# A change to a kernel

A Trainium2 kernel in raw Bass. Each change is traced through the code before it is run; then its result is given, and at the end why.

## The inputs

From the reference program:

~~~python
D_MODEL = 2048
BATCH = 1
SEQ = 256
DEPTH = 2
POOL_WIDTH = D_MODEL // 2
POOL_WINDOWS = (2, 4, 8, 16)
POOL_GROUP = POOL_WIDTH // len(POOL_WINDOWS)
HEAD_DIM = 128
N_HEADS = (D_MODEL - POOL_WIDTH) // HEAD_DIM
N_KV = 2
GROUP_SIZE = N_HEADS // N_KV
ATT_WIDTH = N_HEADS * HEAD_DIM
KV_WIDTH = N_KV * HEAD_DIM
CMP_LEN = 32
CMP_STRIDE = 16
SLC_LEN = 64
SLC_TOPK = 16
WIN = 512
Q_BLOCK = 128
SLC_Q_CHUNK = 32
D_FF = -(-8 * D_MODEL // (3 * 256)) * 256
IN_COLS = POOL_WIDTH + ATT_WIDTH + 6 * KV_WIDTH + 3 * N_HEADS
NORM_EPS = 1e-6
NEG_INF = -1e30
FORCE_BONUS = 1e3
kernel_name = "hymba_pool_nsa_alibi_adaln_block"
_drawn_inputs = setup_inputs
def setup_inputs(seed: int = 0) -> dict:
    key = jax.random.key(seed)
    ks = jax.random.split(key, 17)
    f32 = jnp.float32
    nrm = lambda k, shape, s: jax.random.normal(k, shape, f32) * s
    L = DEPTH
    return {
        "x": nrm(ks[0], (BATCH, SEQ, D_MODEL), 1.0),
        "c": nrm(ks[1], (BATCH, D_MODEL), 1.0),
        "w_ada": nrm(ks[2], (L, D_MODEL, 6 * D_MODEL), 0.5 * D_MODEL ** -0.5),
        "b_ada": nrm(ks[3], (L, 6 * D_MODEL), 0.02),
        "norm_g": 1.0 + nrm(ks[4], (L, 2, D_MODEL), 0.05),
        "w_in": nrm(ks[5], (L, D_MODEL, IN_COLS), D_MODEL ** -0.5),
        "q_gain": 1.0 + nrm(ks[6], (L, HEAD_DIM), 0.05),
        "k_gain": 1.0 + nrm(ks[7], (L, 3, HEAD_DIM), 0.05),
        "pe_cmp": nrm(ks[8], (L, 2, CMP_LEN, HEAD_DIM), 0.5),
        "w_cmp1": nrm(ks[9], (L, 2, CMP_LEN * HEAD_DIM, HEAD_DIM), (CMP_LEN * HEAD_DIM) ** -0.5),
        "w_cmp2": nrm(ks[10], (L, 2, HEAD_DIM, HEAD_DIM), HEAD_DIM ** -0.5),
        "w_pool": nrm(ks[11], (L, len(POOL_WINDOWS), POOL_GROUP, POOL_GROUP), POOL_GROUP ** -0.5),
        "pool_scale": 1.0 + nrm(ks[12], (L, POOL_WIDTH), 0.05),
        "w_out": nrm(ks[13], (L, D_MODEL, D_MODEL), D_MODEL ** -0.5),
        "w_gate_up": nrm(ks[14], (L, D_MODEL, 2 * D_FF), D_MODEL ** -0.5),
        "w_down": nrm(ks[15], (L, D_FF, D_MODEL), D_FF ** -0.5),
    }
def setup_inputs(seed=0):
    import zlib
    import numpy as np
    out = dict(_drawn_inputs(seed))
    spreads = {}
    factors = {'q_gain': 8.0, 'k_gain': 8.0, 'pool_scale': 4.175}
    for name, (base, spread) in spreads.items():
        noise = np.random.default_rng([zlib.crc32(name.encode()), seed]).standard_normal(out[name].shape)
        drawn = base * np.exp(spread * noise) if base else spread * noise
        out[name] = __import__('jax').numpy.asarray(drawn.astype(out[name].dtype))
    for name, factor in factors.items():
        out[name] = (out[name] * factor).astype(out[name].dtype)
    return out
~~~

## The kernel

This version passes the check below. Parts that the changes do not touch are left out, as marked.

~~~python
from collections import namedtuple
from contextlib import ExitStack
import numpy as np
import concourse.bass as bass
from concourse import mybir
ALU = mybir.AluOpType
ACT = mybir.ActivationFunctionType
F32 = mybir.dt.float32
F32R = mybir.dt.float32r
I32 = mybir.dt.int32
X = mybir.AxisListType.X
P = 128
D, T, DEPTH = 2048, 256, 2
TOKS = T // P
KT = D // P
# ... lines 16 to 29 left out
T_U0, T_POOL, T_PASS2, T_MLP = 26, (32, 37), 44, 52
# ... lines 31 to 33 left out
PART_KT = 12
PARTS = 3
LAST_KT = FF // P - PARTS * PART_KT
PART_UP, LAST_UP = PART_KT // 2, LAST_KT // 2
PART_G, LAST_G = PART_KT // 4, LAST_KT // 4
PART_TILES = 4 * PART_UP + 4 * PART_G
LAST_TILES = 4 * LAST_UP + 4 * LAST_G
TILES = T_MLP + PARTS * PART_TILES + LAST_TILES
assert TILES % 4 == 0 and PART_TILES % 4 == 0 and FF % (2 * FCH) == 0
def half_of(t):
    return 2 * (t - sum(d < t for d in DIRECT))
# ... lines 45 to 51 stand in the diff
C_KV, C_Q, C_U, C_PASS1, C_PASS2, C_MLP = 0, 2, 4, 6, 10, 14
PART_CHUNKS = PART_UP + 4
CHUNKS = C_MLP + PARTS * PART_CHUNKS + LAST_UP + 4
assert CHUNKS % 2 == 0 and PART_CHUNKS % 2 == 0
STEP_PERIODS = (25, 26, 27, 28, 29, 30, 31, 33, 34, 35, 36, 38, 39, 40, 41, 42, 43, 44)
NSTEP = 16
# ... lines 58 to 64 stand in the diff
    return [m // 4 - 1] if m % 4 == 0 and 1 <= m // 4 <= ups else []
def turned_at(o, ups, m):
# ... lines 67 to 69 left out
S_USE = ordered(
    [(0, 0, "kv"), (13, 0, "logits"), (15, MID, "gates turned"), (28, MID, "q 1")]
    + [(STEP_PERIODS[n], SIDE, f"scores {n}") for n in range(NSTEP)]
    + [(STEP_PERIODS[4 * u + 4], MID, f"cmp probs {u}") for u in range(4)]
    + [(POOLED_AT[i], MID, f"pooled {i}") for i in range(4)])
# ... lines 75 to 81 stand in the diff
       (28, MID, "q 1")]
    + [(STEP_PERIODS[n + 1], SIDE, f"probs {n}") for n in range(NSTEP)]
    + [(MIX_AT[i], MID, f"mix {i}") for i in range(4)]
# ... lines 85 to 93 left out
SH1, SC1, G1, SH2, SC2, G2 = range(6)
AdaGroup = namedtuple("AdaGroup", "layer vec first n")
AdaHalf = namedtuple("AdaHalf", "layer vec f a group place")
ADA_K = D // 2
ADA_RING, ADA_SLOTS = 3, 15
# ... lines 99 to 107 left out
def ada_order():
    return [AdaHalf(g.layer, g.vec, g.first + f, a, i, a * g.n + f)
            for i, g in enumerate(ADA_GROUPS) for a in range(2) for f in range(g.n)]
ADA_GROUPS = ada_groups()
ADA = ada_order()
GROUP = 8
# ... lines 114 to 122 stand in the diff
    stages = [(0, ROOM[0], 12), (0, {t: 2 for t in range(T_MLP + 7, mlp)}, 4),
              (0, {t: 1 + ((t - mlp) % 3 == 2) for t in range(mlp, TILES)}, 16),
              (1, ROOM[1], 4), (1, {t: 2 for t in range(T_MLP + 7, mlp)}, 4)]
    sums, q = {}, FIRST_HALVES
    for layer, room, groups in stages:
# ... lines 128 to 132 left out
            q += n
        assert q == end, "no room"
# ... lines 135 to 145 stand in the diff
    turn, of = 0, None
    rings = {q: ada_ring(layer, t) for (layer, t), qs in ADA_SUMS.items() for q in qs}
    for q in range(len(ADA)):
        if q < FIRST_HALVES:
# ... lines 150 to 155 left out
        n, before = last.get(s, (0, None))
# ... lines 157 to 162 left out
ADA_SLOT = ada_slots()
ADA_NEXT = {before: q for q, (_, _, before) in enumerate(ADA_SLOT)}
X_PIECES = [q for q, (s, _, _) in enumerate(ADA_SLOT) if s >= FIRST_SLOTS]
X_NEW, X_LAST = X_PIECES[:4], X_PIECES[-1]
# ... lines 167 to 170 left out
GATE_GROUPS = [g for g in ADA_GROUPS if g.vec in (G1, G2)]
# ... lines 172 to 175 left out
K_ID, K_ONE, K_DIST, K_CMP, K_SEEN = 0, 128, 256, 512, 512 + 2 * 8 * NC
# ... lines 177 to 196 left out
def pool_matrices():
    out = np.zeros((P, len(POOL_WINDOWS), 3 * P), np.float32)
    t = np.arange(T)
    for i, w in enumerate(POOL_WINDOWS):
        count = np.minimum(t + 1, w)
# ... lines 202 to 206 left out
class Place:
    def __init__(self):
        self.layer = self.part = None
    def value(self, n, per_layer, per_part=0):
        if self.part is not None and per_part:
            n = self.part * per_part + n
        if self.layer is not None:
            n = self.layer * per_layer + n
        return n
class Count:
    def __init__(self, sem, per_layer, per_part=0, start=0):
        self.sem, self.per_layer, self.per_part, self.start = sem, per_layer, per_part, start
    def at(self, here, n):
        return here.value(n + self.start, self.per_layer, self.per_part)
# ... lines 221 to 227 stand in the diff
            return ctx.enter_context(nc.sbuf_tensor(name, shape, dt))
        def count(name, per_layer=0, per_part=0, start=0):
            return Count(ctx.enter_context(nc.semaphore(name)), per_layer, per_part, start)
# ... lines 231 to 237 left out
        cond = sb("cond", [P, D])
        gate = sb("gate", [P, D])
        cv, nv = sb("cv", [P, CV_N]), sb("nv", [P, NV_N])
        mod = sb("mod", [P, 4, KT])
        half_sum, gate_col = sb("half_sum", [P, GROUP]), sb("gate_col", [P, KT])
        k_sb = sb("k_sb", [P, K_N])
        bufa = sb("bufa", [P, 2, 512])
        bufb = sb("bufb", [P, 2, 512])
        uc = sb("uc", [P, 1024])
# ... lines 247 to 249 left out
        pT = sb("pT", [P, 2, 512])
        pooledT = sb("pooledT", [P, 2, T])
# ... lines 252 to 270 left out
        ident = k_sb[:, K_ID:K_ID + P]
        ones = k_sb[:, K_ONE:K_ONE + P]
        gate_w = [part[:].rearrange("p k t -> p (k t)")[:, 0:24 * KT] for part in (a_hi, a_lo)]
        ps = [ctx.enter_context(nc.psum_tensor(f"ps{b}", [P, 512], F32)) for b in range(8)]
        a_uses, b_uses = A_MLP + PARTS * 3 + 2, B_MLP + PARTS * 3 + 2
        bank_s = Bank(ps[4], count("s_full", len(S_USE)), count("s_free", len(S_USE), 0, 1))
        bank_m = Bank(ps[7], count("m_full", len(M_USE)), count("m_free", len(M_USE), 0, 1))
# ... lines 278 to 292 left out
        rs_ready, norm_staged = count("rs_ready", 2), count("norm_staged", 16)
        norm_hi, h_ready = count("norm_hi", 16), count("h_ready", 16)
        x_updated = count("x_updated", 16 + 8 * PARTS + 8, 8)
        squared = count("squared", 16, 0, 8)
# ... lines 297 to 304 stand in the diff
        exped, fac_ready, p_ready = count("exped", NSTEP), count("fac_ready", NSTEP), count("p_ready", NSTEP)
        cmp_biased, cmp_exped, cmp_ready = count("cmp_biased", 2), count("cmp_exped", 2), count("cmp_ready", 2)
        mix_hi, heads_hi = count("mix_hi", 4), count("heads_hi", 4)
        dve_step = count("dve_step")
        stored = count("stored")
        def chunk_bank(c, tok):
# ... lines 311 to 318 stand in the diff
            return u, g, q, g * REP + n % REP, (q + 1) * P
        block = ctx.enter_context(nc.Block())
        @block.sync
        def _(sp):
            sp.dma_start(nv[:], vec_all).then_inc(nv_landed.sem, 16)
            sp.dma_start(x[:].rearrange("p q d -> p (q d)"), x_turned).then_inc(turned_landed.sem, 16)
            sp.dma_start(k_sb[:], const).then_inc(first_landed.sem, 16)
            flat = stream.rearrange("l t p c -> (l t) p c")
            def load(n):
                s, cols = n % 4, tile_cols(n % TILES)
                if n in RAW_AFTER:
                    sp.wait_ge(ada_summed.sem, RAW_AFTER[n])
                if 4 <= n < 4 + T_Q0[0]:
                    sp.wait_ge(gemm_done.sem, gemm_done.start + 4 * (n - 3))
# ... lines 333 to 338 stand in the diff
                for t in range(TILES):
                    if t not in DIRECT and layer * TILES + t + 4 < DEPTH * TILES:
# ... lines 341 to 346 stand in the diff
                sp.dma_start(rows[:, :, n * 512:(n + 1) * 512], x[:, :, n * 512:(n + 1) * 512])\
                    .then_inc(stored.sem, 16)
            sp.wait_ge(stored.sem, 64)
        @block.gpsimd
        def _(pool):
            for q, (s, _, before) in enumerate(ADA_SLOT[:FIRST_HALVES]):
                if before is not None:
                    pool.wait_ge(ada_summed.sem, before + 1)
                pool.dma_start(ada_buf[s], w_ada[q]).then_inc(ada_first[s].sem, 16)
            def load_ada(q):
                s, _, before = ADA_SLOT[q]
                if before is not None:
# ... lines 359 to 365 stand in the diff
                for t in range(TILES):
                    if layer == 0 and t == X_FROM:
                        pool.wait_ge(gemm_done.sem, gemm_done.start + 4 * X_FROM)
# ... lines 369 to 374 left out
                    if layer == 0 and t == X_TO:
                        pool.wait_ge(ada_summed.sem, X_LAST + 1)
                        for tok in range(TOKS):
                            pool.dma_start(x[:, tok, :], x_in[tok * P:(tok + 1) * P, :]).then_inc(x_landed.sem, 16)
                    if layer == 0 and t == 43:
                        pool.wait_ge(bank_s.full.sem, bank_s.full.at(here, S_USE[f"scores {NSTEP - 1}"] + 1))
                        for i in range(4):
                            load_ada(ADA_LATE + i)
                    if layer == 0 and t == 45:
                        pool.wait_ge(bank_b.full.sem, bank_b.full.at(here, B_USE["heads 3"] + 1))
# ... lines 385 to 387 left out
        def _(pe):
            here = Place()
            def chunk(c):
                out = []
                for tok in range(TOKS):
                    b = chunk_bank(c, tok)
                    out.append((ps[b], chunk_free[b].sem, chunk_free[b].at(here, c // 2)))
# ... lines 395 to 398 left out
            def tile(t, banks, rows, first, last, between=None):
                h = half_of(t)
                for a in range(2):
# ... lines 402 to 404 left out
                    for tok in range(TOKS):
                        bank, free, value = banks[tok]
                        if first and a == 0:
                            pe.wait_ge(free, value)
# ... lines 409 to 427 left out
            def norm_turn(which, j):
                bank, uses = (bank_a, A_USE) if j % 2 == 0 else (bank_b, B_USE)
                pe.wait_ge(bank.free.sem, bank.free.at(here, uses[f"norm{which} {j}"]))
                pe.wait_ge(norm_staged.sem, norm_staged.at(here, 8 * (which - 1) + j + 1))
# ... lines 432 to 436 left out
                mm.then_inc(bank.full.sem, 1)
# ... lines 438 to 464 left out
            def first_chunks(chunks):
                for p in range(8):
                    for i, banks in enumerate(chunks):
# ... lines 468 to 472 left out
                        for tok in range(TOKS):
                            bank, free, value = banks[tok]
# ... lines 475 to 560 left out
            def cmp_scores(g):
# ... lines 562 to 573 left out
                mm.then_inc(bank_m.full.sem, 1)
            def scores(n):
# ... lines 576 to 580 left out
                pe.matmul(bank_s.tile[:, 0:2 * nk], qT[:, q, h, :], kT[:, :, g, 0:nk], start=True,
                          stop=True).then_inc(bank_s.full.sem, 1)
            def probs_turn(n):
# ... lines 584 to 589 left out
                mm.then_inc(bank_a.full.sem, 1)
            def cmp_probs_turn(u):
# ... lines 592 to 596 left out
                mm.then_inc(bank_s.full.sem, 1)
            def head_out(n):
# ... lines 599 to 610 left out
                if r == REP - 1:
                    pe.wait_ge(bank_s.free.sem, bank_s.free.at(here, S_USE[f"cmp probs {u}"] + 1))
                    pe.matmul(bank_b.tile[:], vcmp[:, g, :], pcT[:], start=False, stop=True)\
                        .then_inc(bank_b.full.sem, 1)
# ... lines 615 to 624 left out
            def pooled(i):
# ... lines 626 to 639 left out
                mm.then_inc(bank_s.full.sem, 1)
            def mix(i):
# ... lines 642 to 644 left out
                for d in range(2):
                    for k in range(2):
# ... lines 647 to 660 stand in the diff
                if t == 24:
                    cmp_out()
# ... lines 663 to 673 left out
                    if t == MIX_AT[i]:
                        mix(i)
# ... lines 676 to 682 stand in the diff
                    return (A_MLP, B_MLP)[k % 2] + 3 * o + k // 2
                def bank_of(k):
                    return bank_a if k % 2 == 0 else bank_b
                def turn(k):
# ... lines 687 to 690 left out
                    for i in range(2):
                        for tok in range(TOKS):
                            at = (i * TOKS + tok) * P
                            src = tok * 256 + i * P
                            mm = pe.transpose(bank_of(k).tile[:, at:at + P], bufb[:, k % 2, src:src + P], ident)
                    mm.then_inc(bank_of(k).full.sem, 1)
# ... lines 697 to 703 stand in the diff
                    tile(t0 + m, chunk(c0 + m // 4), h_rows(m % 4), m % 4 == 0, m % 4 == 3, lambda m=m: middle(m))
                for m in range(4 * ups, 4 * (ups + groups)):
                    n, g = divmod(m - 4 * ups, groups)
# ... lines 707 to 713 left out
            for bank in (bank_s, bank_m, bank_a, bank_b):
                pe.sem_inc(bank.free.sem, 1)
            pe.sem_inc(bank_b.full.sem, 4)
# ... lines 717 to 723 stand in the diff
                if layer == 0:
                    first_squares()
# ... lines 726 to 782 left out
        def _(act):
            here = Place()
            def split_hi(t, a):
# ... lines 786 to 790 left out
                act.activation(whi[h % 4][:].rearrange("p k c -> p (k c)"),
                               raw[t % 4][:, a * 1024:(a + 1) * 1024], ACT.Copy).then_inc(hi_ready.sem, 1)
# ... lines 793 to 813 left out
            def copy_window():
                for tok, bank in enumerate((bank_s, bank_m)):
# ... lines 816 to 818 left out
                    act.sem_inc(bank.full.sem, 1)
                    square_heads(bank.tile, ss_win, tok, KV, pooledT[:, tok])
                    act.activation(qT[:, tok, 4:6].rearrange("p h t -> p (h t)"), bank.tile[:, 0:256], ACT.Copy)
                    act.activation(val[:, tok, 1, :], bank.tile[:, 256:512], ACT.Copy).then_inc(bank.free.sem, 1)
            def take(bank, use, dst, src, scale=1.0):
                act.wait_ge(bank.full.sem, bank.full.at(here, use + 1))
                act.activation(dst, src, ACT.Copy, scale=scale).then_inc(bank.free.sem, 1)
            def norm(which, t0):
# ... lines 827 to 838 left out
                act.wait_ge(rs_ready.sem, rs_ready.at(here, which))
                stage(0)
                stage(1)
                for j in range(8):
                    bank, uses = bank_uses[j % 2]
                    use = uses[f"norm{which} {j}"]
                    if j % 2 == 0:
                        act.wait_ge(scale_ready.sem, mod_groups(here.layer, which, j))
                    if j >= 2:
                        act.wait_ge(h_ready.sem, h_ready.at(here, 8 * (which - 1) + j - 1))
                    act.wait_ge(bank.full.sem, bank.full.at(here, use + 1))
# ... lines 850 to 856 left out
                    act.activation(h_hi[:, 2 * j:2 * j + 2, :].rearrange("p k t -> p (k t)"), bufa[:, j % 2, :],
                                   ACT.Copy).then_inc(norm_hi.sem, 1)
# ... lines 859 to 863 left out
            def first_norm():
# ... lines 865 to 870 left out
                for p in range(8):
                    act.wait_ge(first_staged.sem, p // 2 + 1)
                    act.wait_ge(scale_ready.sem, p + 1)
# ... lines 874 to 877 left out
                    act.activation(h_hi[:, 2 * p:2 * p + 2, :].rearrange("p k t -> p (k t)"),
                                   xT[:, 2 * p:2 * p + 2, :].rearrange("p k t -> p (k t)"), ACT.Copy)\
                        .then_inc(norm_hi.sem, 1)
                act.sem_inc(norm_staged.sem, 8)
# ... lines 882 to 894 stand in the diff
                act.wait_ge(squared.sem, squared.at(here, i - 1))
                act.activation(h_hi[:, 8 + 2 * tok:10 + 2 * tok, :].rearrange("p k t -> p (k t)"),
# ... lines 897 to 917 left out
            def heads_to_rows(u):
                g, q = u // TOKS, u % TOKS
                act.wait_ge(bank_b.full.sem, bank_b.full.at(here, B_USE[f"heads {u}"] + 1))
# ... lines 921 to 923 left out
            def mixed(i):
                act.wait_ge(bank_a.full.sem, bank_a.full.at(here, A_USE[f"mix {i}"] + 1))
# ... lines 926 to 932 left out
            def period(t, nxt):
# ... lines 934 to 942 left out
                if t == 12:
                    act.wait_ge(raw_landed[T_GL % 4].sem, raw_landed[T_GL % 4].at(here, 16 * (T_GL // 4 + 1)))
                    act.activation(gate_w[0], raw[T_GL % 4][:, 0:24 * KT], ACT.Copy).then_inc(gl_hi.sem, 1)
                    copy_window()
                if t == 15:
                    act.wait_ge(bank_s.full.sem, bank_s.full.at(here, S_USE["logits"] + 1))
# ... lines 949 to 955 left out
                if t == 21:
                    copy_chunk(19, C_Q, lambda tok: bufb[:, tok, :],
                               lambda tok: qT[:, tok, 4:8].rearrange("p h t -> p (h t)"))
                    act.wait_ge(bank_m.full.sem, bank_m.full.at(here, M_USE["hidden"] + 1))
# ... lines 960 to 1002 left out
                        mixed(i)
                for i in range(4):
# ... lines 1005 to 1011 stand in the diff
                        square(2 * n + tok, n, tok, 8 + 2 * n + tok + 1)
            def take_keys(branch):
                for tok, (bank, uses) in enumerate(((bank_a, A_USE), (bank_b, B_USE))):
# ... lines 1015 to 1021 left out
            def mlp_part(o, ups, groups, last):
                t0, c0 = T_MLP + o * PART_TILES, C_MLP + o * PART_CHUNKS
                tiles = 4 * (ups + groups)
                def silu(k):
                    if k == 0 and o > 0:
                        act.wait_ge(x_updated.sem, x_updated.at(here, 16 + 8 * o))
# ... lines 1028 to 1035 left out
                def rows(k):
                    bank, base = (bank_a, A_MLP) if k % 2 == 0 else (bank_b, B_MLP)
                    act.wait_ge(bank.full.sem, bank.full.at(here, base + 3 * o + k // 2 + 1))
                    act.activation(a_hi[:, 2 * k:2 * k + 2, :].rearrange("p k t -> p (k t)"), bank.tile[:],
                                   ACT.Copy).then_inc(ff_hi.sem, 1)
                for m in range(7 if o == 0 else 0, tiles):
# ... lines 1042 to 1046 left out
                            square(8 + 2 * n + tok, n, tok, 16 + 8 * o + 2 * n + tok + 1)
                    if not (last and m == tiles - 1):
                        split_hi(t0 + m + 1, 0)
# ... lines 1050 to 1065 stand in the diff
                    first_norm()
                else:
                    norm(1, 0)
                act.dma_start(cv[:], vec[layer]).then_inc(cv_landed.sem, 16)
# ... lines 1070 to 1081 left out
        def _(dve):
# ... lines 1083 to 1094 left out
            def ada_sums(halves):
                for q in halves:
                    layer, vec, f, a, group, place = ADA[q]
                    g = ADA_GROUPS[group]
# ... lines 1099 to 1104 stand in the diff
                        whole = mod[:, which, f:f + 1]
                    b = (layer * 6 + vec) * KT + f
                    half = group % 2 * 4 + place % g.n
                    start, total = half_sum[:, half:half + 1], whole
                    if a == 0:
                        start, total = nv[:, b:b + 1], start
                    if q >= g.n:
                        dve.wait_ge(ada_summed.sem, q - g.n + 1)
                    dve.tensor_tensor_reduce(ada_buf[s], ada_buf[s], cond[:, a * ADA_K:(a + 1) * ADA_K], 1.0, start,
                                             ALU.mult, ALU.add, total).then_inc(ada_summed.sem, 1)
                    if place < 2 * g.n - 1:
                        continue
                    first = g.first
                    if vec in (SC1, SC2):
                        b = NV_GAIN + (layer * 2 + (vec == SC2)) * KT + first
                        cols = mod[:, which, first:f + 1]
# ... lines 1121 to 1134 stand in the diff
                    y, e = (r.rearrange("p (q n) -> p q n", q=TOKS)[:, :, 0:v.shape[2]] for r in (y, e))
                else:
                    y, e = y[:, 0:v.shape[1]], e[:, 0:v.shape[1]]
                dve.tensor_scalar(v, v, 1.0 / width, EPS, ALU.mult, ALU.add).then_inc(dve_step.sem, 1)
                dve.wait_ge(dve_step.sem, step())
                inverse_root(v, y, e, done)
            def inverse_root(v, y, e, done):
# ... lines 1142 to 1144 left out
                for i in range(3):
                    dve.tensor_tensor(e, y, y, ALU.mult).then_inc(dve_step.sem, 1)
                    dve.wait_ge(dve_step.sem, step())
                    dve.scalar_tensor_tensor(e, e, -0.5, v, ALU.mult, ALU.mult).then_inc(dve_step.sem, 1)
                    dve.wait_ge(dve_step.sem, step())
                    last = dve.scalar_tensor_tensor(v if i == 2 else y, e, 1.5, y, ALU.add, ALU.mult)
# ... lines 1151 to 1155 left out
            def norm(which, t0):
                dve.wait_ge(squared.sem, squared.at(here, 0 if which == 1 else 8))
# ... lines 1158 to 1164 left out
                for j in range(8):
                    dve.wait_ge(norm_hi.sem, norm_hi.at(here, 8 * (which - 1) + j + 1))
                    dve.tensor_tensor(h_lo[:, 2 * j:2 * j + 2, :].rearrange("p k t -> p (k t)"),
                                      bufa[:, j % 2, :],
                                      h_hi[:, 2 * j:2 * j + 2, :].rearrange("p k t -> p (k t)").bitcast(F32),
                                      ALU.subtract).then_inc(h_ready.sem, 1)
# ... lines 1171 to 1176 stand in the diff
                    dve.tensor_tensor(four, four, root_row.unsqueeze(1).to_broadcast([P, 4, T]), ALU.mult)\
                        .then_inc(first_staged.sem, 1)
# ... lines 1179 to 1187 left out
                dve.wait_ge(bank_a.full.sem, 4)
# ... lines 1189 to 1205 left out
            def head_sums(tok, rows, n, scratch):
                dve.tensor_tensor(scratch, rows, rows, ALU.mult).then_inc(dve_step.sem, 1)
# ... lines 1208 to 1211 left out
            def scale_heads(by, tok, rows, n):
                heads = rows.rearrange("p (n d) -> p n d", n=n)
                part = rows.shape[0]
                dve.tensor_tensor(heads, heads, by[0:part, tok, 0:n].unsqueeze(2).to_broadcast([part, n, DH]),
                                  ALU.mult).then_inc(stage_ready.sem, 1)
# ... lines 1217 to 1221 left out
            def window_keys():
                dve.wait_ge(bank_s.free.sem, bank_s.free.at(here, S_USE["kv"] + 1))
                dve.wait_ge(bank_m.free.sem, bank_m.free.at(here, M_USE["kv"] + 1))
# ... lines 1225 to 1227 left out
            def steepen(g):
                by = k_sb[:, K_UP + REP * g:K_UP + REP * (g + 1)].unsqueeze(1).to_broadcast([P, TOKS, REP])
                dve.tensor_tensor(ss[:], ss[:], by, ALU.mult).then_inc(dve_step.sem, 1)
# ... lines 1231 to 1234 left out
            def blocks(i):
# ... lines 1236 to 1241 left out
                for a in range(2):
                    o = CV["pe"] + i * CMP_LEN + a * CMP_STRIDE
                    pe_cols = cv[:, o:o + CMP_STRIDE].unsqueeze(1).to_broadcast([P, NC, CMP_STRIDE])
                    for g in range(KV):
                        last = dve.tensor_tensor(dst[:, g, :, a * CMP_STRIDE:(a + 1) * CMP_STRIDE],
                                                 src[:, g, a:a + NC, :], pe_cols, ALU.add)
                last.then_inc(blocks_ready.sem, 1)
            def sigmoid_gates():
                use = S_USE["gates turned"]
                dve.wait_ge(bank_s.full.sem, bank_s.full.at(here, use + 1))
# ... lines 1252 to 1257 left out
            def silu_hidden():
# ... lines 1259 to 1264 left out
                dve.tensor_tensor(bufa[0:KV * NC, 0, 0:2 * P], bank_m.tile[0:KV * NC, 0:2 * P], rows, ALU.mult)\
                    .then_inc(bank_m.free.sem, 1)
            def take_cmp():
                use = M_USE["cmp out"]
                rows, scratch = pooledT[0:NC, 1, :], pooledT[0:NC, 0, :]
                dve.wait_ge(bank_m.full.sem, bank_m.full.at(here, use + 1))
                dve.sem_inc(raw_free[T_CMP2 % 4].sem, 1)
                dve.tensor_copy(vcmp[:].rearrange("p g d -> p (g d)"), bank_m.tile[0:NC, 256:512])
                dve.tensor_copy(rows, bank_m.tile[0:NC, 0:256]).then_inc(bank_m.free.sem, 1)
                dve.wait_ge(bank_m.free.sem, bank_m.free.at(here, use + 1))
# ... lines 1275 to 1277 left out
            def cmp_bias(g):
# ... lines 1279 to 1281 left out
                dve.wait_ge(bank_m.full.sem, bank_m.full.at(here, use + 1))
                dve.tensor_tensor(row, bank_m.tile[:, 0:n], k_sb[:, K_CMP + g * n:K_CMP + (g + 1) * n], ALU.add)\
                    .then_inc(bank_m.free.sem, 1)
                dve.wait_ge(bank_m.free.sem, bank_m.free.at(here, use + 1))
                scored = pc[:, g].rearrange("p (q r) c -> p q r c", q=TOKS)
                slopes = k_sb[:, K_DOWN + REP * g:K_DOWN + REP * (g + 1)]
                dve.tensor_tensor(scored, scored, slopes.unsqueeze(1).unsqueeze(3).to_broadcast([P, TOKS, REP, NC]),
                                  ALU.mult).then_inc(dve_step.sem, 1)
# ... lines 1290 to 1309 left out
            def bias(n):
                u, g, q, h, nk = step_of(n)
                use = S_USE[f"scores {n}"]
                if n >= 2:
                    dve.wait_ge(bank_a.full.sem, bank_a.full.at(here, A_USE[f"probs {n - 2}"] + 1))
                dve.wait_ge(bank_s.full.sem, bank_s.full.at(here, use + 1))
# ... lines 1316 to 1339 left out
            def mixed(i):
                dve.wait_ge(mix_hi.sem, mix_hi.at(here, i + 1))
                for d in range(2):
                    k = 2 * i + d
                    last = dve.scalar_tensor_tensor(
                        a_lo[:, k, :], bank_a.tile[:, d * T:(d + 1) * T],
                        cv[:, CV["pool_scale"] + k:CV["pool_scale"] + k + 1],
# ... lines 1347 to 1354 stand in the diff
                    if m == 0 and tok == 0 and here.layer == 0:
                        dve.wait_ge(x_landed.sem, 32)
                    if m > 0:
                        dve.wait_ge(x_updated.sem, x_updated.at(here, 2 * m - 1 + tok))
                    dve.tensor_tensor(buf[:, tok, :], ps[b][:], gate[:, n * 512:(n + 1) * 512], ALU.mult)\
                        .then_inc(chunk_free[b].sem, 1)
                for tok in range(TOKS):
# ... lines 1362 to 1364 left out
                    dve.tensor_tensor(xs, xs, buf[:, tok, :], ALU.add).then_inc(x_updated.sem, 1)
# ... lines 1366 to 1425 left out
            def mlp_part(o, ups, groups, last):
                t0, c0 = T_MLP + o * PART_TILES, C_MLP + o * PART_CHUNKS
                tiles = 4 * (ups + groups)
                def times_up(k):
                    if k >= 2:
                        bank, base = (bank_a, A_MLP) if k % 2 == 0 else (bank_b, B_MLP)
                        dve.wait_ge(bank.full.sem, bank.full.at(here, base + 3 * o + (k - 2) // 2 + 1))
                    for tok in range(TOKS):
                        dve.wait_ge(silu_done.sem, silu_done.at(here, 12 * o + 2 * k + tok + 1))
                        b = chunk_bank(c0 + k, tok)
                        dve.tensor_tensor(bufb[:, k % 2, tok * 256:(tok + 1) * 256],
                                          bufa[:, k % 2, tok * 256:(tok + 1) * 256], ps[b][:, 256:512],
                                          ALU.mult).then_inc(chunk_free[b].sem, 1)
# ... lines 1439 to 1446 left out
                for m in range(7 if o == 0 else 0, tiles):
# ... lines 1448 to 1457 left out
                    conditioning(t0 + here.value(m, 0, PART_TILES))
                if last:
                    if here.layer < DEPTH - 1:
# ... lines 1461 to 1467 stand in the diff
                here.layer = layer
                if layer == 0:
# ... lines 1470 to 1482 left out
def layer_stream(w_in, w_cmp1, w_cmp2, w_pool, w_out, w_gate_up, w_down, pool_m):
# ... lines 1484 to 1497 left out
    for first in (1024, 1536, 0, 512):
# ... lines 1499 to 1512 left out
    for part in range(PARTS + 1):
        ups = PART_UP if part < PARTS else LAST_UP
        first = part * PART_KT
# ... lines 1516 to 1527 left out
def kernel(x, c, w_ada, b_ada, norm_g, w_in, q_gain, k_gain, pe_cmp, w_cmp1, w_cmp2, w_pool, pool_scale,
# ... lines 1529 to 1536 left out
    stream = np.stack([layer_stream(*[f[n][l] for n in ("w_in", "w_cmp1", "w_cmp2", "w_pool", "w_out",
# ... lines 1538 to 1541 left out
    x_turned = f["x"].reshape(T, KT, P).transpose(2, 1, 0).reshape(P, KT * T)
    def columns(*vectors):
        return np.concatenate([v.reshape(-1, P) for v in vectors]).T
    vec = np.stack([columns(f["pool_scale"][l], f["q_gain"][l], f["k_gain"][l], f["pe_cmp"][l])
                    for l in range(DEPTH)])
    arrays = {"x": f["x"].reshape(T, D), "x_turned": np.ascontiguousarray(x_turned), "stream": stream, "w_ada": ada, "vec": np.ascontiguousarray(vec),
              "vec_all": np.ascontiguousarray(columns(f["b_ada"], f["norm_g"])), "c_row": f["c"].reshape(1, D),
              "const": constants()}
    nc = bacc.Bacc("TRN2", target_bir_lowering=False, num_devices=1)
# ... lines 1551 to 1556 stand in the diff
~~~

## The check

Each version is built for the chip and then run in the instruction-level simulator with its race detector on. The run must end, and the outputs must be finite and agree with the reference within bounds. A version can fail by a data race, a semaphore race, a deadlock, NaN or inf, wrong values, a read of memory that it has not written, or a refusal by the build. The simulator fills memory that was never written with NaN and refuses most reads of bytes that still belong to an earlier tile.

## Change 1, to the kernel above

~~~diff
--- before.py
+++ after.py
@@ -45,7 +45,7 @@
 def tile_cols(t):
     return 24 * KT if t == T_GL else 2 * DH if t == T_CMP2 else 1792 if t in T_POOL else 4 * COLS
 UNSPLIT = half_of(T_Q0[0])
-RAW_AFTER = {1: 6, 2: 8, 3: 14}
+RAW_AFTER = {1: 6, 2: 8, 3: 14, 12: 60}
 HALVES = half_of(TILES)
 PART_HALVES = 2 * PART_TILES
 assert HALVES % 4 == 0
@@ -58,7 +58,7 @@
 SIDE, MID = 0, 1
 POOLED_AT = (31, 33, 36, 38)
 MIX_AT = (33, 34, 38, 39)
-SPREAD_AT = (30, 31, 33, 34) + tuple(T_MLP + 12 + 4 * i for i in range(4))
+GATE_AT = (33, T_MLP + 23)
 def done_before(o, ups, m):
     if o == 0 and m in (4, 7):
         return [0] if m == 7 else []
@@ -75,7 +75,7 @@
 M_USE = ordered(
     [(0, 0, "kv"), (14, 0, "hidden"), (24, SIDE, "hidden turned"), (24, MID, "cmp out"),
      (27, MID, "cmp scores 0"), (29, MID, "cmp scores 1")]
-    + [(SPREAD_AT[n], MID, f"gate {n}") for n in range(8)])
+    + [(GATE_AT[n], MID, f"gate {n}") for n in range(2)])
 A_USE = ordered(
     [(-9 + j, 0, f"norm1 {j}") for j in range(0, 8, 2)]
     + [(11, SIDE, "kv 0"), (14, SIDE, "kv 1"), (16, SIDE, "kv 2"), (24, SIDE, "q 0"), (26, SIDE, "kcmp"),
@@ -114,9 +114,9 @@
 FIRST_HALVES = 8 * GROUP
 assert len(ADA) == 2 * 6 * KT * DEPTH
 ATT_SPLIT = [t for t in range(10, T_MLP) if t not in DIRECT]
-ROOM = ({10: 3, 11: 3, 12: 3, 15: 5, 17: 4, 19: 5, 21: 2, 23: 1, 24: 2, 25: 3, 26: 2, 27: 1, 28: 2, 29: 3, 30: 3,
-         31: 4, 33: 4, 34: 4, 35: 2, 36: 3, 38: 3, 39: 4, 40: 2, 41: 3, 42: 2, 43: 3, 44: 2}
-        | {t: 3 for t in range(45, T_MLP)},
+ROOM = ({10: 3, 11: 2, 12: 4, 15: 5, 17: 4, 19: 5, 21: 2, 23: 1, 24: 2, 25: 3, 26: 2, 27: 1, 28: 2, 29: 3, 30: 3,
+         31: 4, 33: 3, 34: 3, 35: 2, 36: 2, 38: 2, 39: 3, 40: 1, 41: 2, 42: 1, 43: 3, 44: 2}
+        | {t: 3 for t in range(45, T_MLP - 1)} | {t: 2 for t in range(T_MLP, T_MLP + 4)},
         {10: 1, 11: 1, 12: 3, 15: 3, 17: 3, 19: 3, 21: 1, 23: 1, 24: 2, 25: 2, 26: 1, 27: 2, 28: 3, 29: 3, 30: 3})
 def ada_schedule():
     mlp = T_MLP + PART_TILES
@@ -135,11 +135,13 @@
     assert q == len(ADA)
     return sums
 ADA_SUMS = ada_schedule()
-RING, X_RING, LATE_RING = (0, 1, 2), (0, 1, 2, 11, 12, 13, 14), (3, 4, 5, 7, 0, 1, 2, 6, 8)
-X_FROM, X_TO, LATE_FROM = 12, 33, 45
+RING, LATE_RING = (0, 1, 2), (3, 4, 5, 7, 0, 1, 2, 6, 8)
+FIRST_RING = (0, 1, 2, 9, 10)
+X_RING = FIRST_RING + (11, 12, 13, 14)
+X_FROM, X_TO, LATE_FROM = 12, 31, 45
 def ada_ring(layer, t):
-    if layer == 0 and X_FROM <= t <= X_TO:
-        return X_RING
+    if layer == 0 and t <= X_TO:
+        return FIRST_RING if t < X_FROM else X_RING
     return LATE_RING if layer == 0 and t >= LATE_FROM else RING
 def ada_slots():
     last, out = {}, []
@@ -221,7 +223,7 @@
 class Bank:
     def __init__(self, tile, full, free):
         self.tile, self.full, self.free = tile, full, free
-def build(nc, x_in, x_turned, stream, w_ada, vec, vec_all, c_row, const, out):
+def build(nc, x_in, x_turned, stream, w_ada, vec, vec_all, c_row, const, gate_row, out):
     ctx = ExitStack()
     with ctx:
         def sb(name, shape, dt=F32):
@@ -297,8 +299,10 @@
         silu_done = count("silu_done", 12 * PARTS + 2 * LAST_UP, 12)
         ff_hi = count("ff_hi", 6 * PARTS + LAST_UP, 6)
         cond_ready = count("cond_ready")
+        c_landed, ones_ready, c_spread = count("c_landed"), count("ones_ready"), count("c_spread")
         ada_summed = count("ada_summed")
-        scale_ready, diag_ready = count("scale_ready"), count("diag_ready")
+        scale_ready = count("scale_ready")
+        gate_stored, gate_landed = count("gate_stored"), count("gate_landed")
         blocks_ready = count("blocks_ready", 2)
         gl_hi, gl_lo = count("gl_hi", 1), count("gl_lo", 1)
         hid_exp = count("hid_exp", 1)
@@ -311,8 +315,9 @@
             return 2 * (c % 2) + tok
         def mod_groups(layer, which, j):
             return SCALE_GROUPS.index((layer, (SC1, SC2)[which - 1], j // 2 * 4, 4)) + 1
-        def gate_turn(layer, n):
-            return GATE_GROUPS.index((layer, (G1, G2)[n // 4], n % 4 * 4, 4))
+        gate_part = (bufb[0:KT, 0, 0:P], uc[0:KT, 0:P])
+        def gate_last(layer, n):
+            return max(q for q, h in enumerate(ADA) if (h.layer, h.vec) == (layer, (G1, G2)[n]))
         def step_of(n):
             u = n // REP
             g, q = u // TOKS, u % TOKS
@@ -333,6 +338,16 @@
                 elif n >= 4:
                     sp.wait_ge(raw_free[s].sem, n // 4)
                 sp.dma_start(raw[s][:, 0:cols], flat[n, :, 0:cols]).then_inc(raw_landed[s].sem, 16)
+            def spread_gate(layer, n):
+                i = 2 * layer + n
+                sp.wait_ge(bank_m.free.sem, layer * len(M_USE) + M_USE[f"gate {n}"] + 2)
+                sp.dma_start(gate_row[i].rearrange("(f c) -> f c", f=KT), gate_part[n]).then_inc(gate_stored.sem, 16)
+                if i == 0:
+                    sp.wait_ge(ada_summed.sem, X_LAST + 1)
+                else:
+                    sp.wait_ge(x_updated.sem, x_updated.start + x_updated.per_layer * layer + (16 if n else 0))
+                sp.wait_ge(gate_stored.sem, 16 * (i + 1))
+                sp.dma_start(gate[:], gate_row[i:i + 1].partition_broadcast(P)).then_inc(gate_landed.sem, 16)
             for n in range(4):
                 load(n)
             for layer in range(DEPTH):
@@ -341,6 +356,8 @@
                         load(layer * TILES + t + 4)
                     for d in FREED_LATE.get(t, ()):
                         load(layer * TILES + d + 4)
+                    if t in GATE_AT:
+                        spread_gate(layer, GATE_AT.index(t))
             rows = out.rearrange("(q p) d -> p q d", p=P)
             for n in range(4):
                 sp.wait_ge(x_updated.sem, DEPTH * x_updated.per_layer - 8 + 2 * (n + 1))
@@ -359,7 +376,7 @@
                     pool.wait_ge(ada_summed.sem, before + 1)
                 pool.dma_start(ada_buf[s], w_ada[q]).then_inc(ada_landed[s].sem, 16)
             here = Place()
-            for q in range(FIRST_HALVES, FIRST_HALVES + ADA_RING):
+            for q in range(FIRST_HALVES, FIRST_HALVES + len(FIRST_RING)):
                 load_ada(q)
             for layer in range(DEPTH):
                 here.layer = layer
@@ -647,14 +664,13 @@
                         mm = pe.matmul(bank_a.tile[:, d * T:(d + 1) * T], w[:, i % 2, k, d * P:(d + 1) * P],
                                        pooledT[:, k, :], start=(k == 0), stop=(k == 1))
                 mm.then_inc(bank_a.full.sem, 1)
-            def spread(t):
-                if t not in SPREAD_AT:
+            def gate_turn(t):
+                if t not in GATE_AT:
                     return
-                n = SPREAD_AT.index(t)
-                pe.wait_ge(diag_ready.sem, gate_turn(here.layer, n) + 1)
+                n = GATE_AT.index(t)
+                pe.wait_ge(ada_summed.sem, gate_last(here.layer, n) + 1)
                 pe.wait_ge(bank_m.free.sem, bank_m.free.at(here, M_USE[f"gate {n}"]))
-                pe.matmul(bank_m.tile[:], ones, gate[:, n % 4 * 512:(n % 4 + 1) * 512], start=True, stop=True)\
-                    .then_inc(bank_m.full.sem, 1)
+                pe.transpose(bank_m.tile[0:KT, 0:P], gate_col[:], ident).then_inc(bank_m.full.sem, 1)
             def middle(t):
                 if t == 15:
                     gates_turn()
@@ -676,7 +692,7 @@
                 for i in range(4):
                     if t == POOLED_AT[i]:
                         pooled(i)
-                spread(t)
+                gate_turn(t)
             def mlp_part(o, ups, groups):
                 t0, c0 = T_MLP + o * PART_TILES, C_MLP + o * PART_CHUNKS
                 def use(k):
@@ -697,7 +713,7 @@
                 def middle(m):
                     for k in turned_at(o, ups, m):
                         turn(k)
-                    spread(t0 + here.value(m, 0, PART_TILES))
+                    gate_turn(t0 + here.value(m, 0, PART_TILES))
                 if o == 0:
                     norm(2, t0, (chunk(c0), chunk(c0 + 1)))
                 for m in range(8 if o == 0 else 0, 4 * ups):
@@ -717,7 +733,13 @@
             pe.sem_inc(bank_b.free.sem, 4)
             for s in range(4):
                 pe.sem_inc(raw_free[s].sem, T_Q0[0] // 4)
+            pe.wait_ge(ones_ready.sem, 1)
+            pe.wait_ge(c_landed.sem, 32)
+            for i in range(4):
+                pe.matmul(ps[i][:], pooledT[0:1, 0, 0:P], (bufa, bufb)[i // 2][0:1, i % 2, :], start=True, stop=True)\
+                    .then_inc(c_spread.sem, 1)
             pe.wait_ge(first_landed.sem, 16)
+            pe.wait_ge(cond_ready.sem, 4)
             for layer in range(DEPTH):
                 here.layer = layer
                 chunks = (chunk(C_KV), chunk(C_KV + 1), window_chunk())
@@ -882,13 +904,12 @@
                 act.sem_inc(hi_ready.sem, UNSPLIT)
                 split_hi(T_Q0[0], 0)
                 split_hi(T_Q0[0], 1)
-            def spread(t):
-                if t not in SPREAD_AT:
+            def take_gate(t):
+                if t not in GATE_AT:
                     return
-                n = SPREAD_AT.index(t)
-                act.wait_ge(bank_m.full.sem, bank_m.full.at(here, M_USE[f"gate {n}"] + 1))
-                act.activation(gate[:, n % 4 * 512:(n % 4 + 1) * 512], bank_m.tile[:], ACT.Copy)\
-                    .then_inc(bank_m.free.sem, 1)
+                n = GATE_AT.index(t)
+                act.wait_ge(gate_stored.sem, 16 * (2 * here.layer + n))
+                take(bank_m, M_USE[f"gate {n}"], gate_part[n], bank_m.tile[0:KT, 0:P])
             def square(i, n, tok, updated):
                 if updated is not None:
                     act.wait_ge(x_updated.sem, x_updated.at(here, updated))
@@ -1005,7 +1026,7 @@
                     if t == POOLED_AT[i]:
                         take(bank_s, S_USE[f"pooled {i}"], pooledT[:].rearrange("p k t -> p (k t)"),
                              bank_s.tile[:])
-                spread(t)
+                take_gate(t)
                 if t in (46, 48, 50):
                     n = (t - 46) // 2
                     for tok in range(TOKS):
@@ -1050,16 +1071,19 @@
                         split_hi(t0 + m + 1, 1)
                     for k in turned_at(o, ups, m):
                         rows(k)
-                    spread(t0 + here.value(m, 0, PART_TILES))
+                    take_gate(t0 + here.value(m, 0, PART_TILES))
                 if last:
                     if here.layer < DEPTH - 1:
                         split_hi(TILES, 0)
                         split_hi(TILES, 1)
                     for tok in range(TOKS):
                         square(14 + tok, 3, tok, 16 + 8 * o + 6 + tok + 1)
-            act.dma_start(cond[:], c_row.partition_broadcast(P)).then_inc(cond_ready.sem, 16)
-            act.wait_ge(cond_ready.sem, 16)
-            act.activation(cond[:], cond[:], ACT.Silu).then_inc(cond_ready.sem, 1)
+            for i, part in enumerate((bufa, bufb)):
+                act.dma_start(part[0:1].rearrange("p a b -> p (a b)"), c_row[:, i * ADA_K:(i + 1) * ADA_K])\
+                    .then_inc(c_landed.sem, 16)
+            for i in range(4):
+                act.wait_ge(c_spread.sem, i + 1)
+                act.activation(cond[:, i * 512:(i + 1) * 512], ps[i][:], ACT.Silu).then_inc(cond_ready.sem, 1)
             for layer in range(DEPTH):
                 here.layer = layer
                 if layer == 0:
@@ -1099,6 +1123,10 @@
                     s, n, _ = ADA_SLOT[q]
                     dve.wait_ge((ada_first if q < FIRST_HALVES else ada_landed)[s].sem, 16 * (n + 1))
                     if vec in (G1, G2):
+                        n_gate = 2 * layer + (vec == G2)
+                        if n_gate and f == 0 and a == 1:
+                            before = divmod(n_gate - 1, 2)
+                            dve.wait_ge(bank_m.full.sem, before[0] * len(M_USE) + M_USE[f"gate {before[1]}"] + 1)
                         whole = gate_col[:, f:f + 1]
                     else:
                         which = (SH1, SC1, SH2, SC2).index(vec)
@@ -1121,14 +1149,6 @@
                         dve.wait_ge(ada_summed.sem, q + 1)
                         dve.scalar_tensor_tensor(cols, cols, 1.0, nv[:, b:b + g.n], ALU.add, ALU.mult)\
                             .then_inc(scale_ready.sem, 1)
-                    elif vec in (G1, G2):
-                        dve.wait_ge(ada_summed.sem, q + 1)
-                        dve.tensor_tensor(gate[:, first * P:(f + 1) * P].rearrange("p (f c) -> p f c", f=4),
-                                          ident.unsqueeze(1).to_broadcast([P, 4, P]),
-                                          gate_col[:, first:f + 1].unsqueeze(2).to_broadcast([P, 4, P]), ALU.mult)\
-                            .then_inc(diag_ready.sem, 1)
-            def spread_landed(n):
-                dve.wait_ge(bank_m.free.sem, bank_m.free.at(here, M_USE[f"gate {n}"] + 1))
             def rstd(v, width, done=None):
                 y, e = root[0:v.shape[0]], root_err[0:v.shape[0]]
                 if len(v.shape) == 3:
@@ -1171,6 +1191,8 @@
                     for t in after.get(j, ()):
                         split_lo(t0 + t, 0)
                         split_lo(t0 + t, 1)
+                    if which == 2:
+                        ada_sums(ADA_SUMS.get((here.layer, t0 + j), ()))
             def first_norm():
                 def staged(g):
                     four = xT[:, 4 * g:4 * g + 4, :]
@@ -1347,8 +1369,8 @@
                         a_hi[:, k, :].bitcast(F32), ALU.mult, ALU.subtract)
                 last.then_inc(bank_a.free.sem, 1)
             def into_x(m, t, c, n, buf):
-                if m in range(4) or m in range(8, 12):
-                    spread_landed(m if m < 4 else m - 4)
+                if m in (0, 8):
+                    dve.wait_ge(gate_landed.sem, 16 * (2 * here.layer + (m == 8) + 1))
                 for tok in range(TOKS):
                     b = chunk_bank(c, tok)
                     dve.wait_ge(gemm_done.sem, gemm_done.at(here, 2 * half_of(t) + 2 + tok + 1))
@@ -1461,7 +1483,8 @@
                         split_lo(TILES, 0)
                         split_lo(TILES, 1)
                 down(3)
-            dve.wait_ge(cond_ready.sem, 17)
+            dve.memset(pooledT[0:1, 0, 0:P], 1.0).then_inc(ones_ready.sem, 1)
+            dve.wait_ge(cond_ready.sem, 4)
             dve.wait_ge(nv_landed.sem, 16)
             dve.wait_ge(first_landed.sem, 16)
             for layer in range(DEPTH):
@@ -1551,6 +1574,7 @@
     args = [nc.dram_tensor(n, a.shape, mybir.dt.from_np(a.dtype), kind="ExternalInput").ap()
             for n, a in arrays.items()]
     out = nc.dram_tensor("out", (T, D), F32, kind="ExternalOutput").ap()
-    build(nc, *args, out)
+    gate_row = nc.dram_tensor("gate_row", (2 * DEPTH, D), F32, kind="Internal").ap()
+    build(nc, *args, gate_row, out)
     r = run_bass_kernel_spmd(nc, [arrays], core_ids=[0])
     return r.results[0]["out"].reshape(1, T, D)
~~~

### Trace

1. The diff, in order.
- `RAW_AFTER` gains `12: 60`, so the load of raw slot 0 waits on `ada_summed`.
- `SPREAD_AT` (8 uses) becomes `GATE_AT = (33, 75)`, so `M_USE` has two gate uses of `ps[7]`.
- `ROOM[0]` is redistributed over periods, now including 52 to 55.
- The rings become `FIRST_RING` (slots 9, 10 added), `X_RING` of 9 slots, and `X_TO` 31.
- `gate_row` is a DRAM scratch. New counts are `c_landed`, `ones_ready`, `c_spread`, `gate_stored`, `gate_landed`. `diag_ready` goes.
- SP gains `spread_gate`. Pool preloads 5 pieces instead of 3.
- PE gains `gate_turn` and four start-up matmuls into `ps[0..3]`.
- ACT gains `take_gate` and takes Silu from PSUM into `cond`.
- DVE gains a wait before G sums, loses the diagonal, and calls `ada_sums` inside `norm(2)`. It gains a memset of ones and one `gate_landed` wait per gate.

2. Start-up broadcast. Two ACT DMAs fill `bufa[0:1]` and `bufb[0:1]`, each adding 16 to `c_landed`. PE waits for 32, the full total of both, so both have landed. The ones row comes from the DVE memset, and PE waits `ones_ready` 1. Each matmul has K=1, M=128, N=512: one 2 KiB bank of fp32, which the Trainium skill's PSUM page gives as the limit. ACT waits `c_spread` i+1 and reads bank i. The increment sits on the matmul itself. PE then waits `cond_ready` 4 before its main loop reuses banks 0 to 3, and DVE waits 4 before reading `cond`. The four increments replace 16+1, and both ends agree. The layout of `ada_buf` is left out, so overlap with `bufa` or `pooledT` cannot be checked.

3. `RAW_AFTER[12] = 60`. Does it block? The first 64 pieces are the SH1 and SC1 sums of layer 0, and `FIRST_HALVES = 64`. The load of tile 12 also waits for `gemm_done` on tile 8. Nothing printed makes the first 60 sums need tile 12. Closed on the printed lines.

4. Counts of `bank_m`. `free` starts at 1, so after use u it holds u+2. SP waits `layer * len(M_USE) + use + 2`, which is the value after `take` increments. PE waits `free.at(use)`, and ACT waits full use+1. The transpose takes `gate_col` [128,16] to [16,128], inside the bank.

5. Store and broadcast. For i=0, SP waits `bank_m.free`, stores `gate_part[0]`, waits `gate_stored` 16, then issues the broadcast. The DMA page requires exactly that wait for a DMA reading what another wrote, and it is present. ACT waits `16 * (2 * layer + n)` before writing the next part. For n=1, SP waits `x_updated` 16 in the layer. The per-layer total is 16+24+8 = 48, and m = 0..7 give 16, so all reads of the old gate precede the overwrite. For layer 1, n=0, the wait is 48. DVE waits `gate_landed` 16, 32, 48, 64 at m = 0 and 8. These agree.

6. Overwrite of `gate_col`. For each later gate, DVE waits for the previous transpose's `bank_m.full` at `f == 0 and a == 1`, the first piece that writes `gate_col`. With `n_gate` = 1, `before` is (0, 0), the gate turned at period 33. Closed by `dve.wait_ge(bank_m.full.sem, ...)`.

7. `ROOM[0]` total. Periods 10 to 30 give 42, 31 gives 46, 33 to 44 bring it to 70, 45 to 50 add 18 for 88, and 52 to 55 add 8 for 96. The stage needs 12 groups of 8, which is 96. So pieces 64 to 159 are placed, and periods 52 to 55 hold 152 to 159. The "no room" assertion holds.

8. Rings. Pieces with period ≤ 31 end at 64+46-1 = 109. Whether the turn restarts on a new ring is left out. If it does, slots 9 and 10 last carry 108 and 109, beyond `X_LAST` = 104. Could the gate broadcast meet them, if those slots lie in `gate`? SP reaches it at t=33 after `load(37)`, whose `raw_free` wait needs tile 33 split. The printed ACT MLP loop splits one tile ahead, and whether DVE's split of 33 comes after the period 31 sums depends on its period. The layout and the DVE period are left out, so this stays unproven either way.

9. Who executes the sums of 52 to 55? DVE's MLP loop is `for m in range(7 if o == 0 else 0, tiles)`, ending in `conditioning(t0 + here.value(m, 0, PART_TILES))`, so in part 0 it starts at period 59. The new lines in `norm`, inside `for j in range(8)`, are `if which == 2: ada_sums(ADA_SUMS.get((here.layer, t0 + j), ()))`. With `t0` = 52, j = 0..3 execute 152 to 159, as required. j = 4, 5, 6 find no entry, because the next stage begins at `T_MLP + 7`.

10. What does j = 7 find? The period is 59. Stage two is `(0, {t: 2 for t in range(T_MLP + 7, mlp)}, 4)`, so `ADA_SUMS[(0, 59)]` holds 160 and 161. `norm` now executes them. The MLP loop then starts at m = 7 and calls `conditioning(59)`. The body of `conditioning` is left out, but before the change no printed path other than this call served period 59, and those pieces had to be summed. So 160 and 161 are summed twice.

11. Effect of the repetition. The first pass writes `ada_buf[s]` in place as product with `cond` and raises `ada_summed` to 161 and 162. Pool's `load_ada` of the next piece in that slot (169 if the nine-slot late ring runs on unbroken) waits for `before + 1` = 161 and may then DMA into `ada_buf[s]`. The second pass waits only for `ada_landed` at piece 160's old value and for `ada_summed` 157, both already met. It reads and writes `ada_buf[s]` again with nothing ordering it against Pool's refill. That is a data race on SBUF.

12. The count afterwards. The second pass raises `ada_summed` to 164 while only 162 distinct pieces are summed. Every later Pool wait of the form `before + 1` is met two sums early, so refills can hit slots that DVE has not yet read. Without a detector, `half_sum` for G2 columns 0 and 1 would also hold sums of w·c·c instead of w·c, or of the next piece's data.

13. Other waits. `gate_turn` at 75 waits for 192. Stage two places two per period, 59 to 74, which gives 192, and with the surplus it passes early. No deadlock follows, since surplus increments only loosen waits. Layer 1 repeats the fault, because stage five has the same range.

14. Weighing. The start-up broadcast and the DRAM round trip for the gate close on their waits. The double execution at period 59 follows from the printed loop bounds. Its first visible result is an unordered refill of an `ada_buf` slot against the repeated sum, and wrong gate values come behind it. The forecast is a data race. The remaining doubt is the unprinted body of `conditioning`.

Verdict before the run: it fails with a data race (chance of passing: 12 in 100).

### Result

The version failed with a data race.

~~~text
RaceCondition: Single-core race (core 0)
READ(pT) without proper synchronization with prior op WRITE(pT) that updates ada_landed8 to 64, but this READ only waited on ada_landed8 >= 48. The prior op is SDMA packets on SWDGE queue 0 (qPoolDynamic) engines 0,1,2,3,4,5,6,7,8,9,10,11,12,13,14,15 (#171 on engine 0).
Prior Instruction I-1153 :  PL DMACopy wait:S[ada_summed]>=161 out=[dt.float32@pT_set:[[1024, 128], [1, 1024]]] in=[dt.float32@w_ada_set+22151168:[[1024, 128], [1, 1024]]] queue=qPoolDynamic mode=Copy oob_is_err=True cce_op=AluOpType.bypass single_packet=False ant_dge_precooked=False  update:S[ada_landed8]+=16
Current Instruction I-17151 : DVE TENSOR_TENSOR_REDUCE wait:S[ada_summed]>=157 out=[dt.float32@pT_set:[[1024, 128], [1, 1024]], dt.float32@half_sum_set:[[8, 128], [1, 1]]] in=[dt.float32@pT_set:[[1024, 128], [1, 1024]], dt.float32@cond_set:[[2048, 128], [1, 1024]], dt.float32@nv_set+80:[[256, 128], [1, 1]], 1] isa_opcode=174 verify=True op_name=TENSOR_TENSOR_REDUCE rd1_en=True subdim=0 shape=CustomDveShape.TTSS imm2=0.0 row=1 perf_max=0 stateful=False 
~~~

## Trying a fix

Steps 10 and 11 found this. DVE's wait at 157 is piece 160's repeated `q - g.n + 1`; Pool's wait at 161 admits piece 169, whose offset is 169 × 131072, into `pT`. `norm` must leave period 59 to the MLP loop.

~~~diff
--- before.py
+++ after.py
@@ -1192,5 +1192,5 @@
                         split_lo(t0 + t, 0)
                         split_lo(t0 + t, 1)
-                    if which == 2:
+                    if which == 2 and j < 7:
                         ada_sums(ADA_SUMS.get((here.layer, t0 + j), ()))
             def first_norm():
~~~

With `j < 7`, `norm` sums 152 to 159 in periods 52 to 55, and the MLP loop alone sums 160 and 161 at `m` = 7. `ada_summed` then rises once per piece, in both layers. Surplus counts vanish, so `gate_turn` at 75 truly waits for 192, which periods 59 to 74 supply. The doubt is a hidden fault: the second gate passes through `uc`, whose other users at period 75 are partly unprinted. A pass is likely. Chance of passing: 85 in 100.

The patched version failed with a data race.

~~~text
RaceCondition: Single-core race (core 0)
WRITE(uc) without proper synchronization with prior op WRITE(uc) that updates ada_landed7 to 128, but this WRITE only waited on ada_landed7 >= 112. The prior op is SDMA packets on SWDGE queue 0 (qPoolDynamic) engines 0,1,2,3,4,5,6,7,8,9,10,11,12,13,14,15 (#202 on engine 0).
Prior Instruction I-1215 :  PL DMACopy wait:S[ada_summed]>=192 out=[dt.float32@uc_set:[[1024, 128], [1, 1024]]] in=[dt.float32@w_ada_set+26214400:[[1024, 128], [1, 1024]]] queue=qPoolDynamic mode=Copy oob_is_err=True cce_op=AluOpType.bypass single_packet=False ant_dge_precooked=False  update:S[ada_landed7]+=16
Current Instruction I-13760 : ACT Activation wait:S[m_full]>=8 out=[dt.float32@uc_set:[[1024, 16], [1, 128]]] in=[dt.float32@ps7_set:[[512, 16], [1, 128]], 0, 1, 0] func=ActivationFunctionType.Copy  update:S[m_free]++1
~~~

### A second try, on top of the first

The first try's fault is gone; it hid another. ACT's `take_gate` writes `gate_part[1]`, which lies in `uc`, and waits for `m_full` 8: `gate 1` is use 7 of `M_USE`. Pool's DMA into `uc` has offset 26214400 = 200 × 131072, so it loads piece 200, and its wait for `ada_summed` 192 names piece 191 as the slot's last. The turn at period 75 waits for the same 192, so refill and gate write start from one count with no order between them; either can destroy the other. The fault is the change's `uc[0:KT, 0:P]`. The repair needs 128 columns outside the piece ring, idle from period 75 until the store. `pooledT` has 512 columns, too few for a 1024-column slot, and its last printed reads in the layer are `mix`, done by period 39.

~~~diff
--- before.py
+++ after.py
@@ -316,5 +316,5 @@
         def mod_groups(layer, which, j):
             return SCALE_GROUPS.index((layer, (SC1, SC2)[which - 1], j // 2 * 4, 4)) + 1
-        gate_part = (bufb[0:KT, 0, 0:P], uc[0:KT, 0:P])
+        gate_part = (bufb[0:KT, 0, 0:P], pooledT[0:KT, 0, 0:P])
         def gate_last(layer, n):
             return max(q for q, h in enumerate(ADA) if (h.layer, h.vec) == (layer, (G1, G2)[n]))
~~~

No printed MLP line touches `pooledT`. ACT's `mixed` waits on the last `mix` in `bank_a`, which orders `take_gate` after PE's reads. DVE's `gate_landed` wait at `m == 8` follows SP's store, and the next layer's scratch writes come behind `x_updated`. No count and no space total changes. The risk is an unprinted MLP user of `pooledT`, or a further fault in layer 1; a pass is still the likelier end. Chance of passing: 82 in 100.

The patched version passed the check.

The runs confirm both cures in the simulator; the patched version was not run on a chip. `j < 7`, tested alone, removed the first race; the move to `pooledT` ran only on top of it. That `pooledT` is idle rested partly on left-out lines, a guess the pass supports. No wait was added, and no part of the change is given up. Taking slot 7 out of `LATE_RING`, with Pool's preloads at periods 43 and 45 changed to match, would also separate the gate from the refills.

## Why change 1 failed

The rule comes from the messages, and the Trainium skill's DMA page agrees: data has landed only once the DMA's full increment has arrived. An in-place sum whose increment frees its slot may therefore run only once for each piece loaded. Before the change the call in the MLP loop was the only printed one that served period 59.

The second rule is that a buffer in the piece ring belongs to the next refill as soon as its last sum is counted. A gate row put there needs an order against that refill, up to the end of SP's store. Before the change ACT copied the spread gate straight into `gate`, so no gate row passed through `uc`.

A chip is harmed as well: `ada_buf[s]` is multiplied in place, so a repeat uses either w·c·c or incoming data, and each repeated period puts `ada_summed` two further ahead of the real sums, releasing later refills early. In `uc`, the gate row or the incoming piece can be overwritten before it is read.

The trace in hindsight. The forecast was right about the first failure, and for the real cause. Step 10 decided it; steps 11 and 12 gave the mechanism.

The first repaired run supports step 10's inference that `conditioning` serves period 59: with `j < 7` no other printed call sums 160 and 161, and the run went on to the turn at period 75. Both messages fit step 11's late ring that runs on unbroken over nine slots, since each refill, 169 and 200, waits for the sum of the piece nine before it, 160 and 191, and the 40 places from 160 in slot 8 to 200 are four rings and four places, which ends at slot 7 in `LATE_RING`.

Step 8 rested on left-out lines: `X_LAST` = 104 needs the unprinted slot rule, and the buffer layout stays open. Step 3 leaned on the unprinted `T_Q0`. Step 5 checked the gate's semaphores but never asked what else uses `uc` at period 75. That was the second fault, hidden behind the first, so step 14's word that the gate's round trip closes holds for the waits it lists and not for the buffer. The patched version passed with both layers in the run.

To carry over. When a change adds a second place that executes a per-period schedule, list the periods each place covers and check the boundary: here the loop to j = 7 and the loop from m = 7 both served period 59, and in-place sums with counted increments cannot be run twice on one loaded piece. When it borrows a buffer, also ask who else reads or writes that buffer while it is borrowed: `uc` was a slot of the ring that Pool refills.
